# A change to a kernel

A Trainium2 kernel in Tile for eight cores. Each change is traced through the code before it is run; then its result is given, and at the end why.

## The inputs

From the reference program:

~~~python
D_MODEL = 1024
BATCH = 1
SEQ = 2048
DEPTH = 1
CHUNK = 64
QBLOCK = 128
EPS = 1e-6
NEG_INF = -1e30
DA_HEADS = 4
DA_QK_DIM = 64
DA_V_DIM = 128
DA_WIDTH = DA_HEADS * DA_V_DIM
GDN_HEADS = 4
GDN_K_DIM = 128
GDN_V_DIM = 128
GDN_WIDTH = GDN_HEADS * GDN_V_DIM
CONV_K = 4
GDN_CONV_DIM = 2 * GDN_HEADS * GDN_K_DIM + GDN_HEADS * GDN_V_DIM
N_BRANCH = 2
N_GROUPS = 4
EXPERTS_PER_GROUP = 8
N_EXPERTS = N_GROUPS * EXPERTS_PER_GROUP
TOP_K = 2
D_EXPERT = 512
MOE_BLOCK = 128
IN_SPLITS = [DA_HEADS * 2 * DA_QK_DIM, DA_HEADS * 2 * DA_QK_DIM, DA_HEADS * DA_V_DIM,
             GDN_HEADS * GDN_K_DIM, GDN_HEADS * GDN_K_DIM, GDN_HEADS * GDN_V_DIM, GDN_HEADS * GDN_V_DIM,
             GDN_HEADS, GDN_HEADS, N_BRANCH * D_MODEL]
D_IN = sum(IN_SPLITS)
kernel_name = 'hybrid_diffattn_gdn_hmoe_adaln'
~~~

The reference program's inputs, by name, type and shape, before any split over the cores:

~~~text
x: bfloat16 [1, 2048, 1024]
c: bfloat16 [1, 1024]
w_ada: bfloat16 [1, 1024, 6144]
b_ada: bfloat16 [1, 6144]
norm1_gain: bfloat16 [1, 1024]
w_in: bfloat16 [1, 1024, 5640]
da_q_norm: bfloat16 [1, 64]
da_k_norm: bfloat16 [1, 64]
da_lambda_q1: bfloat16 [1, 64]
da_lambda_k1: bfloat16 [1, 64]
da_lambda_q2: bfloat16 [1, 64]
da_lambda_k2: bfloat16 [1, 64]
da_out_norm: bfloat16 [1, 128]
gdn_conv: bfloat16 [1, 4, 1536]
gdn_a_log: bfloat16 [1, 4]
gdn_dt_bias: bfloat16 [1, 4]
gdn_out_norm: bfloat16 [1, 128]
w_branch_a: bfloat16 [1, 512, 1024]
w_branch_b: bfloat16 [1, 512, 1024]
w_out: bfloat16 [1, 1024, 1024]
norm2_gain: bfloat16 [1, 1024]
w_group: bfloat16 [1, 1024, 4]
b_group: bfloat16 [1, 4]
w_router: bfloat16 [1, 1024, 32]
b_router: bfloat16 [1, 32]
w1: bfloat16 [1, 32, 1024, 512]
w3: bfloat16 [1, 32, 1024, 512]
w2: bfloat16 [1, 32, 512, 1024]
~~~

## The kernel

This version passes the check below. Parts that the changes do not touch are left out, as marked.

~~~python
import math
import numpy as np
import ml_dtypes
import concourse.bass as bass
from concourse import mybir
from concourse.kernels.custom_comms import mesh
F = mybir.dt.float32
H = mybir.dt.float16
FR = mybir.dt.float32r
B = mybir.dt.bfloat16
I32 = mybir.dt.int32
U32 = mybir.dt.uint32
ACT = mybir.ActivationFunctionType
OP = mybir.AluOpType
AX = mybir.AxisListType
G8 = [list(range(8))]
EPS = 1e-6
def input_shard_spec():
    c8 = ("core_a", "core_b", "hbm")
    return {"w_ada": (None, None, c8), "b_ada": (None, c8)}
def _consts():
    i = np.arange(128)
# ... lines 23 to 40 left out
    m = np.zeros((8, 128, 256), np.float32)
    sl = np.zeros((8, 1, 4096), np.float32)
    kpos = (np.arange(8)[:, None, None] * 128 + np.arange(2)[None, :, None] * 1024 + np.arange(128)[None, None, :]).reshape(8, 256)
    for r in range(8):
        slope = 2.0 ** (-8.0 * (r // 2 + 1) / 4)
# ... lines 46 to 51 left out
        sl[r, 0] = row.reshape(-1)
# ... lines 53 to 62 left out
def kernel(tc, ins, outs):
    nc = tc.nc
    dbg = {o.name: o for o in outs[1:]}
    V, S, T, P = nc.vector, nc.scalar, nc.tensor, nc.gpsimd
    pid = nc.partition_id()
# ... lines 68 to 76 left out
    es = ExitStack()
    with es:
        pc = es.enter_context(tc.sbuf_pool(name="pc", bufs=1))
        ps = es.enter_context(tc.psum_pool(name="ps", bufs=1))
        def psum(shape, dt=F, tag="mm", name="pst"):
            return ps.tile(shape, dt, tag=tag, bufs={"mm": 4, "tp": 2, "at": 2}[tag], name=name)
        rows = pc.tile([96, 128], B, name="rows")
# ... lines 84 to 89 left out
        csb = pc.tile([128, 1280], B, name="csb")
        nc.sync.dma_start(csb[:], d_cb[:, :])
        wada = pm.tile([128, 8, 768], B, name="wada")
        wsrc = ins["w_ada"][0].rearrange("(k p) f -> p k f", p=128)
        for hh in range(2):
            nc.sync.dma_start(wada[:, hh * 4:hh * 4 + 4, :], wsrc[:, hh * 4:hh * 4 + 4, :])
        cst = pc.tile([128, 642], F, name="cst")
        nc.sync.dma_start(cst[:], d_cf[:, :])
        misc = pc.tile([128, 8], F, name="misc")
        nc.sync.dma_start(misc[:], d_misc[bass.ds(pid, 1), :, :].rearrange("o p f -> p (o f)"))
        xo = pc.tile([128, 2, 1024], B, name="xo")
        xh = pm.tile([8, 1024], B, name="xh")
# ... lines 102 to 113 left out
        identr = pc.tile([128, 128], FR, name="identr")
        V.tensor_copy(identr[:], identb)
        identh = pc.tile([128, 128], H, name="identh")
        V.tensor_copy(identh[:], identb)
        onesr = csb[:, 1024:1152]
        ones2r = pc.tile([128, 2], FR, name="ones2r")
        V.tensor_copy(ones2r[:], csb[:, 1024:1026])
        half2r = pc.tile([128, 2], FR, name="half2r")
        V.tensor_copy(half2r[:], cst[:, 640:642])
        negh = pc.tile([128, 1], F, name="negh")
        V.memset(negh[:], -0.5)
        def rsq(dst, src, eps):
            V.tensor_scalar(dst, src, eps, None, OP.add)
            P.tensor_tensor(dst, dst, negh[0:dst.shape[0], :].to_broadcast(list(dst.shape)), OP.pow)
        cols = pc.tile([128, 96], F, name="cols")
# ... lines 129 to 137 left out
        modc = pc.tile([128, 48], F, name="modc")
        th = pm.tile([128, 8], F, name="th")
        S.activation(th[:], cols[:, 0:8], ACT.Tanh, scale=0.5)
        sc = pm.tile([128, 8], F, name="sc")
        V.scalar_tensor_tensor(sc[:], th[:], 1.0, cols[:, 0:8], OP.add, OP.mult)
        V.tensor_scalar(sc[:], sc[:], 0.5, None, OP.mult)
        s2 = pm.tile([128, 8, 2], B, name="s2")
# ... lines 145 to 150 left out
        m6 = pm.tile([128, 6], F, name="m6")
        m12 = pm.tile([128, 12], F, name="m12")
# ... lines 153 to 156 left out
        m8 = pm.tile([128, 8, 6], F, name="m8")
        mesh.tile_mesh_allgather_device(tc, m8[:], m6[:], "R P F -> S P R F", replica_groups=G8)
        V.tensor_copy(modc[:], m8[:].rearrange("p r j -> p (r j)"))
        A1 = pc.tile([128, 8], F, name="A1")
        V.scalar_tensor_tensor(A1[:], modc[:, 8:16], 1.0, cols[:, 14:22], OP.add, OP.mult)
        V.tensor_scalar(A1[:], A1[:], 32.0, None, OP.mult)
        A2 = pc.tile([128, 8], F, name="A2")
        es_r = ExitStack()
        recv = es_r.enter_context(tc.sbuf_pool(name="recv", bufs=1))
        RA = recv.tile([97, 8, 512], FR, name="RA")
        RV = recv.tile([128, 8, 260], H, name="RV")
        RB = recv.tile([128, 8, 512], H, name="RB")
        RG = recv.tile([128, 8, 2], F, name="RG")
        zt = pc.tile([128, 2, 512], F, name="zt")
        gt = pc.tile([128, 2, 2048], H, name="gt")
        es_w = ExitStack()
        pw = es_w.enter_context(tc.sbuf_pool(name="pw", bufs=1))
        hT = pw.tile([128, 8, 2, 132], H, name="hT")
        def xnorm(dst, src, n):
            junk = pm.tile([128, 1024], F, tag="junk", bufs=1, name="junk")
            ss = pm.tile([128, 1], F, tag="ss", bufs=3, name="ss")
            S.activation(junk[0:n, :], src, ACT.Square, accum_out=ss[0:n, :])
            rsq(ss[0:n, :], ss[0:n, :], 1024 * EPS)
            S.activation(dst, src, ACT.Copy, scale=ss[0:n, 0:1])
        xn = pm.tile([128, 2, 1024], F, name="xn")
        xhn = pm.tile([8, 1024], F, name="xhn")
# ... lines 183 to 204 left out
        V.tensor_scalar(A2[:], A2[:], 32.0, None, OP.mult)
        es_m.close()
        pC = es.enter_context(tc.sbuf_pool(name="pC", bufs=1, side="right"))
        recvC = pC.tile([128, 8, 384], H, name="recvC")
        es_s = ExitStack()
        psnd = es_s.enter_context(tc.sbuf_pool(name="psnd", bufs=1, side="right"))
        def load_cols(c0, n=512):
            wf = pw.tile([128, 8, 512], B, tag="wf", bufs=6, name="wf")
            for hh in range(2):
                nc.sync.dma_start(wf[:, hh * 4:hh * 4 + 4, 0:n], w_in[hh * 512:(hh + 1) * 512, c0:c0 + n].rearrange("(k p) f -> p k f", p=128))
            return wf
        def tokmm(wf, n, t):
            pq = psum([128, 512], tag="mm")
            for k in range(8):
                T.matmul(pq[:, 0:n], hT[:, k, t, 4:132], wf[:, k, 0:n], start=(k == 0), stop=(k == 7))
            return pq
        sendB = psnd.tile([128, 8, 512], H, tag="send", name="sendB")
        sendG = psnd.tile([128, 8, 2], F, name="sendG")
        for sec in range(3):
            wf = load_cols(1536 + sec * 512)
            if sec < 2:
                psc = psum([128, 4, 2, 2], tag="tp")
                si4 = pw.tile([128, 4, 256], F, tag="si4", bufs=2, name="si4")
            for hd in range(4):
# ... lines 229 to 232 left out
                y = pw.tile([128, 2, 128], F, tag="y", bufs=2, name="y")
# ... lines 234 to 236 left out
                tt = pw.tile([128, 256], F, tag="tt", bufs=2, name="tt")
                yf = y[:].rearrange("p t f -> p (t f)")
                S.activation(tt[:], yf, ACT.Tanh, scale=0.5)
                if sec < 2:
                    V.scalar_tensor_tensor(si4[:, hd, :], tt[:], 1.0, yf, OP.add, OP.mult)
                    sq = pw.tile([128, 256], FR, tag="sq", bufs=2, name="sq")
# ... lines 243 to 245 left out
                else:
                    sv = pw.tile([128, 256], H, tag="sv", bufs=2, name="sv")
# ... lines 248 to 252 left out
            if sec < 2:
                rq = pw.tile([128, 8], F, tag="rq", bufs=2, name="rq")
                rsq(rq[:], psc[:, :, :, 0].rearrange("p h t -> p (h t)"), 4 * EPS)
                rqr = pw.tile([128, 8], FR, tag="rqr", bufs=2, name="rqr")
# ... lines 257 to 270 left out
        dta = pw.tile([128, 2, 4], B, name="dta")
        nc.sync.dma_start(dta[:, 0, :], ins["gdn_dt_bias"][0, :].partition_broadcast(128))
        nc.sync.dma_start(dta[:, 1, :], ins["gdn_a_log"][0, :].partition_broadcast(128))
        ea = pw.tile([128, 4], F, name="ea")
        S.activation(ea[:], dta[:, 1, :], ACT.Exp)
        bg = pw.tile([128, 2, 8], F, name="bg")
# ... lines 277 to 279 left out
        beta = pw.tile([128, 2, 4], F, name="beta")
        S.activation(beta[:], bg[:, :, 0:4], ACT.Tanh, scale=0.5)
        V.tensor_scalar(beta[:], beta[:], 0.5, 0.5, OP.mult, OP.add)
        zz = pw.tile([128, 2, 4], F, name="zz")
        for t in range(2):
            V.tensor_tensor(zz[:, t, :], bg[:, t, 4:8], dta[:, 0, :], OP.add)
        az = pw.tile([128, 2, 4], F, name="az")
# ... lines 287 to 297 left out
        sendV = psnd.tile([128, 8, 260], H, name="sendV")
# ... lines 299 to 309 left out
        sendQ = psnd.tile([64, 8, 512], FR, tag="send", name="sendQ")
        wqk = [load_cols(0), load_cols(512)]
        wfs = pw.tile([128, 8, 8, 2, 64], B, name="wfs")
        for qk in range(2):
            (V, P)[qk].tensor_copy(wfs[:, :, :, qk, :], wqk[qk][:].rearrange("p k (s d) -> p k s d", d=64))
        for g in range(2):
            raw4 = pw.tile([128, 4, 256], F, tag="si4", bufs=2, name="raw4")
            psc = psum([128, 4, 2, 2], tag="tp")
            for s in range(4):
# ... lines 319 to 323 left out
                sq = pw.tile([128, 256], FR, tag="sq", bufs=2, name="sq")
# ... lines 325 to 327 left out
            rq = pw.tile([128, 16], F, tag="rq", bufs=2, name="rq")
            rsq(rq[:], psc[:].rearrange("p s t e -> p (s t e)"), 64 * EPS)
            rqr = pw.tile([128, 16, 64], FR, tag="rqr2", bufs=1, name="rqr2")
# ... lines 331 to 343 left out
        for t in range(2):
            pq = tokmm(wf, 512, t)
            tt = pw.tile([128, 512], F, tag="tz", bufs=2, name="tz")
# ... lines 347 to 349 left out
        for c in range(4):
            wf = load_cols(3592 + c * 512)
            for t in range(2):
                pq = tokmm(wf, 512, t)
                tt = pw.tile([128, 512], F, tag="tz", bufs=2, name="tz")
                S.activation(tt[:], pq[:], ACT.Tanh, scale=0.5)
                V.tensor_scalar(gt[:, t, c * 512:(c + 1) * 512], tt[:], 0.5, 0.5, OP.mult, OP.add)
        es_w.close()
        nlam = pc.tile([128, 1], F, name="nlam")
        with tc.sbuf_pool(name="plam", bufs=1) as pl:
            lt = pl.tile([128, 4, 64], B, name="lt")
            for n, nm in enumerate(("da_lambda_q1", "da_lambda_k1", "da_lambda_q2", "da_lambda_k2")):
                nc.sync.dma_start(lt[:, n, :], ins[nm][0, :].partition_broadcast(128))
            pr = pl.tile([128, 2, 64], F, name="pr")
            V.tensor_tensor(pr[:], lt[:, 0::2, :], lt[:, 1::2, :], OP.mult)
            sm = pl.tile([128, 2], F, name="sm")
            V.tensor_reduce(sm[:], pr[:], AX.X, OP.add)
            ex = pl.tile([128, 2], F, name="ex")
# ... lines 368 to 378 left out
        sendC = psnd.tile([128, 8, 384], H, tag="send", name="sendC")
# ... lines 380 to 383 left out
        be, gg = RG[:, :, 0], RG[:, :, 1]
        gcl = pg.tile([128, 16], F, name="gcl")
        gc, gl = gcl[:, 0:8], gcl[:, 8:16]
        onesf = pg.tile([128, 128], F, name="onesf")
        V.memset(onesf[:], 1.0)
        gh = pg.tile([128, 2, 8], F, name="gh")
        for a in range(2):
            V.tensor_scalar(gh[:, a, :], gg, hm[a], None, OP.mult)
        ggc = pg.tile([128, 8], F, name="ggc")
# ... lines 393 to 397 left out
        egl = pg.tile([128, 2, 8], F, name="egl")
        V.tensor_copy(gcl[:], p1[:, 0:16])
        S.activation(egl[:].rearrange("p a t -> p (a t)"), p1[:, 16:32], ACT.Exp)
        ngc = pg.tile([128, 8], F, name="ngc")
        V.tensor_scalar(ngc[:], gc, -1.0, None, OP.mult)
        egc = pg.tile([128, 8], F, name="egc")
        S.activation(egc[:], gc, ACT.Exp)
        bex = pg.tile([128, 8], F, name="bex")
        V.tensor_tensor(bex[:], be, egc[:], OP.mult)
        kdx = pg.tile([128, 8], F, name="kdx")
        V.tensor_tensor(kdx[:], gl, gc, OP.subtract)
        S.activation(kdx[:], kdx[:], ACT.Exp)
        QD = pg.tile([128, 8, 128], FR, name="QD")
        KV = pg.tile([128, 8, 256], FR, name="KV")
        QK = pg.tile([128, 8, 128], FR, name="QK")
        kd = pg.tile([128, 8, 128], FR, name="kd")
        TT = pg.tile([128, 8, 128], FR, name="TT")
        es_g2 = ExitStack()
        pg2 = es_g2.enter_context(tc.sbuf_pool(name="pg2", bufs=1, side="right"))
        LT = pg2.tile([128, 8, 128], F, name="LT")
        Tm = pg2.tile([128, 8, 128], FR, name="Tm")
# ... lines 419 to 421 left out
        for t in range(8):
# ... lines 423 to 427 left out
            er = pg2.tile([128, 128], F, tag="er", bufs=2, name="er")
            S.activation(er[:], pgc[:, 0:128], ACT.Exp)
            DT = pg2.tile([128, 128], F, tag="DT", bufs=2, name="DT")
# ... lines 431 to 441 left out
        for n in range(6):
            for q4 in range(2):
                sl4 = slice(q4 * 4, q4 * 4 + 4)
                LM = pg2.tile([128, 4, 128], FR, tag="LM", bufs=2, name="LM")
# ... lines 446 to 449 left out
                X = pg2.tile([128, 4, 128], FR, tag="X", bufs=2, name="X")
# ... lines 451 to 462 left out
        uu = pg3.tile([128, 8, 128], FR, name="uu")
        uh = pg3.tile([128, 8, 2, 128], FR, name="uh")
        AT = pg3.tile([128, 16, 128], FR, name="AT")
        G = pg3.tile([128, 8, 128], FR, name="G")
        St = pg3.tile([128, 17, 256], FR, name="St")
        for t in range(8):
            pu = psum([128, 256], tag="mm")
            T.matmul(pu[:], TT[:, t, :], KV[:, t, :], start=True, stop=True)
            w2 = pg3.tile([128, 2, 128], FR, tag="w2", bufs=2, name="w2")
            wf_ = pg3.tile([128, 128], FR, tag="wf_", bufs=2, name="wf_")
# ... lines 473 to 491 left out
        SE = pg3.tile([128, 8, 128], F, name="SE")
# ... lines 493 to 503 left out
        Sin = pg3.tile([128, 128], FR, name="Sin")
# ... lines 505 to 511 left out
        with tc.sbuf_pool(name="pat", bufs=1) as pt_:
            am = pt_.tile([128, 256], B, name="am")
            nc.sync.dma_start(am[:], d_cm[bass.ds(pid, 1), :, :].rearrange("o p f -> p (o f)"))
            mx = pt_.tile([128, 16, 4], F, name="mx")
            nm = pt_.tile([128, 16], F, name="nm")
            V.memset(mx[:], -3e38)
            def grp(n, off, c, m):
                t, r0 = c // 2, (c % 2) * 4
                return RA[0:n, r0:r0 + m, off + t * 128:off + t * 128 + 128]
            for g in range(4):
# ... lines 522 to 534 left out
                nr = pt_.tile([4, 128], FR, tag="nr", bufs=2, name="nr")
                V.tensor_copy(nr[:], ptr[:])
                nc.sync.dma_start(grp(97, 0, g, 4)[96:97].bitcast(F), nr[:].bitcast(F))
                PT = []
                for kt in range(4 * g + 4):
# ... lines 540 to 545 left out
                    e = pt_.tile([128, 512], H, tag="PT%d" % (kt % 16), bufs=1, name="PT")
                    S.activation(e[:, d * 128:512], pq[:, d * 128:512], ACT.Exp)
                    PT.append(e)
                for rr_ in range(4):
# ... lines 550 to 553 left out
                    il = pt_.tile([128, 1], F, tag="il", bufs=3, name="il")
# ... lines 555 to 559 left out
        es_s.close()
        es_r.close()
        if "d_C" in dbg:
            nc.sync.dma_start(dbg["d_C"][:, :, :], recvC[:])
        if "stop2" in dbg:
            return
        d_y = nc.dram_tensor("d_y", [2048, 1024], B)
        zr = pc.tile([128, 1024], B, name="zr")
        V.memset(zr[:], 0.0)
        for hh in range(4):
            nc.sync.dma_start(d_y[hh * 512:(hh + 1) * 512, :].rearrange("(c p) f -> p c f", p=128), zr[:].unsqueeze(1).to_broadcast([128, 4, 1024]))
        rall = pc.tile([128, 8, 8], F, name="rall")
        gidx = pc.tile([128, 4], U32, name="gidx")
        px1 = es.enter_context(tc.sbuf_pool(name="px1", bufs=1))
        x1 = px1.tile([128, 2, 1024], F, name="x1")
        g2b = px1.tile([128, 1024], F, name="g2b")
        d_h = nc.dram_tensor("d_h", [256, 1024], B)
        d_hall = nc.dram_tensor("d_hall", [2048, 1024], B)
        d_yr = nc.dram_tensor("d_yr", [2048, 1024], B)
        d_o = nc.dram_tensor("d_o", [256, 1024], B)
        d_oall = nc.dram_tensor("d_oall", [2048, 1024], B)
        with tc.sbuf_pool(name="po", bufs=1) as po_:
            def loadw(ap, kk, name):
                wb = po_.tile([128, kk, 1024], B, name=name)
                nc.sync.dma_start(wb[:], ap.rearrange("(k p) f -> p k f", p=128))
                return wb
            wa = loadw(ins["w_branch_a"][0], 4, "wa")
            wbb = loadw(ins["w_branch_b"][0], 4, "wbb")
            wo = loadw(ins["w_out"][0], 8, "wo")
            g1b = po_.tile([128, 1024], F, name="g1b")
            for dst, c0 in ((g1b, 16), (g2b, 40)):
                for hh in range(2):
                    pb = psum([128, 512], tag="mm")
                    for k in range(4):
                        T.matmul(pb[:, k * 128:(k + 1) * 128], modc[:, c0 + hh * 4 + k:c0 + hh * 4 + k + 1].to_broadcast([128, 128]), ident, start=True, stop=True)
                    V.tensor_copy(dst[:, hh * 512:(hh + 1) * 512], pb[:])
            wr = po_.tile([128, 8, 36], B, name="wr")
            nc.scalar.dma_start(wr[:, :, 0:32], ins["w_router"][0].rearrange("(k p) f -> p k f", p=128))
            nc.scalar.dma_start(wr[:, :, 32:36], ins["w_group"][0].rearrange("(k p) f -> p k f", p=128))
            wrf = po_.tile([128, 8, 36], F, name="wrf")
            V.tensor_copy(wrf[:], wr[:])
            rb = po_.tile([128, 36], B, name="rb")
            nc.scalar.dma_start(rb[:, 0:32], ins["b_router"][0, :].partition_broadcast(128))
            nc.scalar.dma_start(rb[:, 32:36], ins["b_group"][0, :].partition_broadcast(128))
            oaT = po_.tile([128, 4, 256], H, name="oaT")
            obT = po_.tile([128, 4, 256], H, name="obT")
            rv = recvC[:].rearrange("p (h m) f -> p h m f", m=2)
            for t in range(2):
                oa = po_.tile([128, 4, 128], F, tag="oa", bufs=2, name="oa")
                V.scalar_tensor_tensor(oa[:], rv[:, :, 1, t * 128:t * 128 + 128], nlam[:, 0:1], rv[:, :, 0, t * 128:t * 128 + 128], OP.mult, OP.add)
                ob = po_.tile([128, 4, 128], F, tag="ob", bufs=2, name="ob")
                V.tensor_copy(ob[:], rv[:, :, t, 256:384])
                ss = po_.tile([128, 8], F, tag="ss8", bufs=2, name="ss8")
                sq = po_.tile([128, 8, 128], F, tag="sq8", bufs=1, name="sq8")
# ... lines 614 to 617 left out
                fin = po_.tile([128, 8], F, tag="fin", bufs=2, name="fin")
# ... lines 619 to 629 left out
            mT = po_.tile([128, 8, 256], H, name="mT")
            for t in range(2):
                mg = po_.tile([128, 1024], H, tag="mg", bufs=2, name="mg")
                for c in range(2):
# ... lines 634 to 639 left out
                    tmp = po_.tile([128, 512], F, tag="tmp", bufs=2, name="tmp")
# ... lines 641 to 648 left out
            h2T = po_.tile([128, 8, 256], F, name="h2T")
            xb = po_.tile([128, 2, 1024], B, name="xb")
            pay = po_.tile([128, 2, 4], F, name="pay")
            gxf = po_.tile([128, 4], F, name="gxf")
            for t in range(2):
# ... lines 654 to 660 left out
                junk = po_.tile([128, 1024], B, tag="junk2", bufs=2, name="junk2")
                ss = po_.tile([128, 1], F, tag="ssx", bufs=2, name="ssx")
                S.activation(junk[:], x1[:, t, :], ACT.Square, accum_out=ss[:])
                rsq(ss[:], ss[:], 1024 * EPS)
                xn2 = po_.tile([128, 1024], F, tag="xn2", bufs=1, name="xn2")
                S.activation(xn2[:], x1[:, t, :], ACT.Copy, scale=ss[:, 0:1])
                V.tensor_copy(xb[:, t, :], xn2[:])
                for hh in range(2):
                    pt = psum([128, 4, 128], tag="tp")
                    for k in range(4):
                        T.transpose(pt[:, k, :], xn2[:, (hh * 4 + k) * 128:(hh * 4 + k + 1) * 128], ident)
                    for k in range(4):
                        kk = hh * 4 + k
# ... lines 674 to 677 left out
                lg = po_.tile([128, 36], F, tag="lg", bufs=2, name="lg")
                V.tensor_tensor(lg[:], pl_[:], rb[:], OP.add)
                sm = po_.tile([128, 12], F, tag="rsm", bufs=2, name="rsm")
# ... lines 681 to 687 left out
                v8 = po_.tile([128, 8], F, tag="v8", bufs=2, name="v8")
                i8 = po_.tile([128, 8], U32, tag="i8", bufs=2, name="i8")
# ... lines 690 to 698 left out
                e7 = po_.tile([128, 2], U32, tag="e7", bufs=2, name="e7")
# ... lines 700 to 702 left out
            pidx = po_.tile([128, 1], F, name="pidx")
            V.tensor_copy(pidx[:], csb[:, 1168:1169])
            V.tensor_scalar(gxf[:], gxf[:], pidx[:, 0:1], None, OP.add)
            V.tensor_copy(gidx[:], gxf[:])
            nc.sync.dma_start(d_h[:, :].rearrange("(t p) f -> p t f", p=128), xb[:])
            mesh.tile_mesh_allgather_device(tc, rall[:], pay[:].rearrange("p t f -> p (t f)"), "R P F -> S P R F", replica_groups=G8)
            mesh.tile_mesh_allgather_device(tc, d_hall[:, :], d_h[:, :], replica_groups=G8)
        if "d_x1" in dbg:
            nc.sync.dma_start(dbg["d_x1"][:, :, :], x1[:])
            nc.sync.dma_start(dbg["d_rall"][:, :, :], rall[:])
        if "stop3" in dbg:
            return
        NB = 8
        with tc.sbuf_pool(name="pe", bufs=1) as pe:
            w1 = pe.tile([128, 32, 512], B, name="w1")
            w3 = pe.tile([128, 32, 512], B, name="w3")
            w2 = pe.tile([128, 16, 1024], B, name="w2")
            for j in range(4):
                nc.sync.dma_start(w1[:, j * 8:(j + 1) * 8, :], ins["w1"][0, bass.ds(pid + 8 * j, 1), :, :].rearrange("o (k p) f -> p (o k) f", p=128))
                nc.scalar.dma_start(w3[:, j * 8:(j + 1) * 8, :], ins["w3"][0, bass.ds(pid + 8 * j, 1), :, :].rearrange("o (k p) f -> p (o k) f", p=128))
                nc.sync.dma_start(w2[:, j * 4:(j + 1) * 4, :], ins["w2"][0, bass.ds(pid + 8 * j, 1), :, :].rearrange("o (k p) f -> p (o k) f", p=128))
            rl = rall[:].rearrange("p r (t f) -> p (r t) f", f=4)
            M4 = pe.tile([128, 4, 16], F, name="M4")
            tmpm = pe.tile([128, 16], F, name="tmpm")
            wt = pe.tile([128, 16], F, name="wt")
            V.memset(wt[:], 0.0)
            for j in range(4):
# ... lines 730 to 732 left out
                for msk, wcol in ((M4[:, j, :], 2), (tmpm[:], 3)):
                    tw = pe.tile([128, 16], F, tag="tw", bufs=2, name="tw")
# ... lines 735 to 737 left out
            onesf = pe.tile([128, 128], F, name="onesf2")
# ... lines 739 to 743 left out
            tot = pe.tile([128, 64], F, name="tot")
            V.tensor_copy(tot[:], pp[:, 64:128])
            d0 = pe.tile([128, 4, 16], F, name="d0")
            V.memset(d0[:], 1.0)
            V.memset(d0[:, :, 0:1], 0.0)
            inc = pe.tile([128, 4, 16], F, name="inc")
            V.tensor_tensor_scan(inc[:].rearrange("p j t -> p (j t)"), d0[:].rearrange("p j t -> p (j t)"), tot[:], 0.0, OP.mult, OP.add)
            nblk = pe.tile([128, 4], F, name="nblk")
            cmpt = pe.tile([128, 4, 16], F, name="cmpt")
            thr = pe.tile([128, 16], F, name="thr")
# ... lines 754 to 756 left out
            bend = pe.tile([128, 4], F, name="bend")
            one4 = pe.tile([128, 4], F, name="one4")
            V.memset(one4[:], 1.0)
            V.tensor_tensor_scan(bend[:], one4[:], nblk[:], 0.0, OP.mult, OP.add)
            bst = pe.tile([128, 4], F, name="bst")
            V.tensor_tensor(bst[:], bend[:], nblk[:], OP.subtract)
            V.tensor_scalar(bst[:], bst[:], 128.0, None, OP.mult)
            pos = pe.tile([128, 4, 16], F, name="pos")
# ... lines 765 to 769 left out
            gs = pe.tile([128, 16], F, name="gs")
            V.tensor_reduce(gs[:], pos[:].rearrange("p j t -> p t j"), AX.X, OP.add)
            V.tensor_scalar(gs[:], gs[:], -1.0, None, OP.add)
            bex_ = pe.tile([128, 20, 4], F, name="bex_")
            V.tensor_tensor(bex_[:], cst[:, 512:532].unsqueeze(2).to_broadcast([128, 20, 4]), bend[:].unsqueeze(1).to_broadcast([128, 20, 4]), OP.is_ge)
            be_ = pe.tile([128, 24], F, name="be_")
            V.tensor_reduce(be_[:, 0:20], bex_[:], AX.X, OP.add)
            V.tensor_scalar(be_[:, 0:20], be_[:, 0:20], 3.0, None, OP.min)
            V.tensor_scalar(be_[:, 20:21], bend[:, 3:4], float(-NB), 0.0, OP.add, OP.max)
            bei = pe.tile([128, 24], I32, name="bei")
            V.tensor_copy(bei[:, 0:21], be_[:, 0:21])
            vals = pe.tile([128, 16, 5], B, name="vals")
            V.tensor_copy(vals[:, :, 0], csb[:, 1152:1168])
            V.tensor_copy(vals[:, :, 1], csb[:, 1168:1169].to_broadcast([128, 16]))
            V.tensor_copy(vals[:, :, 2], wt[:])
            V.tensor_tensor(vals[:, :, 3], wt[:], vals[:, :, 2], OP.subtract)
            V.memset(vals[:, :, 4], 1.0)
            iob = pe.tile([128, 128], B, name="iob")
            V.tensor_copy(iob[:], cst[:, 512:640])
            def block(b, dyn=None):
                sh = pe.tile([128, 16], B, tag="sh", bufs=2, name="sh")
                if dyn is None:
                    V.tensor_scalar(sh[:], gs[:], float(-128 * b), None, OP.add)
                    ev = nc.values_load(bei[0:1, b:b + 1], engines=[mybir.EngineType.PE], min_val=0, max_val=3, skip_runtime_bounds_check_because="clamped to 0..3 above")
                else:
                    V.tensor_tensor(sh[:], gs[:], dyn[0].to_broadcast([128, 16]), OP.add)
                    ev = dyn[1]
                OH = pe.tile([128, 16, 128], B, tag="OH", bufs=2, name="OH")
                V.tensor_tensor(OH[:], iob[:].unsqueeze(1).to_broadcast([128, 16, 128]), sh[:].unsqueeze(2).to_broadcast([128, 16, 128]), OP.is_equal)
                pv = psum([128, 8], tag="tp")
                for t in range(16):
                    T.matmul(pv[:, 0:5], OH[:, t, :], vals[:, t, :], start=(t == 0), stop=(t == 15))
                sl = pe.tile([128, 8], F, tag="sl", bufs=3, name="sl")
                V.tensor_copy(sl[:, 0:5], pv[:, 0:5])
                V.tensor_scalar(sl[:, 5:6], sl[:, 0:1], 128.0, sl[:, 1:2], OP.mult, OP.add)
                V.tensor_scalar(sl[:, 6:7], sl[:, 4:5], -4096.0, 4096.0, OP.mult, OP.add)
                V.tensor_tensor(sl[:, 6:7], sl[:, 6:7], sl[:, 5:6], OP.add)
                V.tensor_tensor(sl[:, 7:8], sl[:, 2:3], sl[:, 3:4], OP.add)
                si = pe.tile([128, 2], U32, tag="si", bufs=3, name="si")
                V.tensor_copy(si[:], sl[:, 5:7])
                xg = pe.tile([128, 1024], B, tag="xg", bufs=2, name="xg")
                P.indirect_dma_start(out=xg[:], out_offset=None, in_=d_hall[:, :], in_offset=bass.IndirectOffsetOnAxis(ap=si[:, 0:1], axis=0))
                xT = pe.tile([128, 8, 128], B, tag="xT", bufs=2, name="xT")
                pt = psum([128, 8, 128], B, tag="tp")
                for k in range(8):
                    T.transpose(pt[:, k, :], xg[:, k * 128:(k + 1) * 128], identb)
                for k in range(8):
                    if k % 2:
                        V.tensor_scalar(xT[:, k, :], pt[:, k, :], A2[:, k:k + 1], modc[:, 24 + k:25 + k], OP.mult, OP.add)
                    else:
                        S.activation(xT[:, k, :], pt[:, k, :], ACT.Identity, scale=A2[:, k:k + 1], bias=modc[:, 24 + k:25 + k])
                p1 = psum([128, 512], tag="mm")
                p3 = psum([128, 512], tag="mm")
                for k in range(8):
                    T.matmul(p1[:], xT[:, k, :], w1[:, bass.ds(ev * 8 + k, 1), :].rearrange("p o f -> p (o f)"), start=(k == 0), stop=(k == 7))
                    T.matmul(p3[:], xT[:, k, :], w3[:, bass.ds(ev * 8 + k, 1), :].rearrange("p o f -> p (o f)"), start=(k == 0), stop=(k == 7))
                th = pe.tile([128, 512], F, tag="th", bufs=2, name="th")
                S.activation(th[:], p1[:], ACT.Silu)
                hid = pe.tile([128, 512], B, tag="hid", bufs=2, name="hid")
                V.tensor_tensor(hid[:], th[:], p3[:], OP.mult)
                pt2 = psum([128, 4, 128], B, tag="tp")
                for k in range(4):
                    T.transpose(pt2[:, k, :], hid[:, k * 128:(k + 1) * 128], identb)
                hT2 = pe.tile([128, 4, 128], B, tag="hT2", bufs=2, name="hT2")
                V.tensor_copy(hT2[:], pt2[:])
                yo = pe.tile([128, 1024], B, tag="yo", bufs=2, name="yo")
                for c in range(2):
                    py = psum([128, 512], tag="mm")
                    for k in range(4):
                        T.matmul(py[:], hT2[:, k, :], w2[:, bass.ds(ev * 4 + k, 1), c * 512:(c + 1) * 512].rearrange("p o f -> p (o f)"), start=(k == 0), stop=(k == 3))
                    S.activation(yo[:, c * 512:(c + 1) * 512], py[:], ACT.Copy, scale=sl[:, 7:8])
                P.indirect_dma_start(out=d_y[:, :], out_offset=bass.IndirectOffsetOnAxis(ap=si[:, 1:2], axis=0), in_=yo[:], in_offset=None, bounds_check=2047, oob_is_err=False)
            for b in range(NB):
                block(b)
            nx = nc.values_load(bei[0:1, 20:21], min_val=0, max_val=19 - NB, skip_runtime_bounds_check_because="at most 19 blocks hold 2048 slots of 4 experts")
            boff = pe.tile([128, 1], F, name="boff")
            V.memset(boff[:], float(-128 * NB))
            with tc.For_i(0, nx, 1) as iv:
                ev = nc.values_load(bei[0:1, bass.ds(iv + NB, 1)], engines=[mybir.EngineType.PE], min_val=0, max_val=3, skip_runtime_bounds_check_because="clamped to 0..3 above")
                block(None, (boff[:, 0:1], ev))
                V.tensor_scalar(boff[:], boff[:], -128.0, None, OP.add)
            mesh.tile_mesh_alltoall_device(tc, d_yr[:, :].rearrange("(s p j) f -> p s (j f)", s=8, p=128), d_y[:, :].rearrange("(s p j) f -> p s (j f)", s=8, p=128), "R P S F -> S P R F", replica_groups=G8)
        with tc.sbuf_pool(name="pf", bufs=1) as pf:
            ob_ = pf.tile([128, 2, 1024], B, name="ob_")
            for t in range(2):
                ya = pf.tile([128, 1024], B, tag="ya", bufs=2, name="ya")
                yb = pf.tile([128, 1024], B, tag="yb", bufs=2, name="yb")
                for n, yy in ((0, ya), (1, yb)):
                    P.indirect_dma_start(out=yy[:], out_offset=None, in_=d_yr[:, :], in_offset=bass.IndirectOffsetOnAxis(ap=gidx[:, 2 * t + n:2 * t + n + 1], axis=0))
                ys = pf.tile([128, 1024], F, tag="ys", bufs=2, name="ys")
                V.tensor_tensor(ys[:], ya[:], yb[:], OP.add)
                V.tensor_tensor(ys[:], ys[:], g2b[:], OP.mult)
                V.tensor_tensor(ob_[:, t, :], ys[:], x1[:, t, :], OP.add)
            nc.sync.dma_start(d_o[:, :].rearrange("(t p) f -> p t f", p=128), ob_[:])
            mesh.tile_mesh_allgather_device(tc, d_oall[:, :], d_o[:, :], replica_groups=G8)
            for t in range(2):
                nc.sync.dma_start(outs[0][0][t * 1024:(t + 1) * 1024, :].rearrange("(r p) f -> r (p f)", r=8), d_oall[:, :].rearrange("(r t p) f -> t r (p f)", r=8, t=2)[t])
~~~

## The check

Each version is built for the chip and then run in the instruction-level simulator with its race detector on. The run must end, and the outputs must be finite and agree with the reference within bounds. A version can fail by a data race, a semaphore race, a deadlock, NaN or inf, wrong values, a read of memory that it has not written, or a refusal by the build. The simulator fills memory that was never written with NaN and refuses most reads of bytes that still belong to an earlier tile. Tile gives a tile its slot at its first write; tiles of one tag take their slots in the order in which the code first writes them, while other ready work may be reordered; a deadlock over slots is found when the kernel is built.

## Change 1, to the kernel above

~~~diff
--- before.py
+++ after.py
@@ -38,6 +38,7 @@
     b[:, 1024:1152] = 1.0
     b[:, 1152:1168] = i[None, :16]
     b[:, 1168] = i
+    b[:, 1169:1185] = (np.arange(16) % 2) * 8 + np.arange(16) // 2
     m = np.zeros((8, 128, 256), np.float32)
     sl = np.zeros((8, 1, 4096), np.float32)
     kpos = (np.arange(8)[:, None, None] * 128 + np.arange(2)[None, :, None] * 1024 + np.arange(128)[None, None, :]).reshape(8, 256)
@@ -204,8 +205,12 @@
         V.scalar_tensor_tensor(A2[:], modc[:, 32:40], 1.0, cols[:, 22:30], OP.add, OP.mult)
         V.tensor_scalar(A2[:], A2[:], 32.0, None, OP.mult)
         es_m.close()
-        pC = es.enter_context(tc.sbuf_pool(name="pC", bufs=1, side="right"))
+        es_o = ExitStack()
+        pC = es_o.enter_context(tc.sbuf_pool(name="pC", bufs=1, side="right"))
         recvC = pC.tile([128, 8, 384], H, name="recvC")
+        wa = pC.tile([128, 4, 1024], B, name="wa")
+        wbb = pC.tile([128, 4, 1024], B, name="wbb")
+        wo = pC.tile([128, 8, 1024], B, name="wo")
         es_s = ExitStack()
         psnd = es_s.enter_context(tc.sbuf_pool(name="psnd", bufs=1, side="right"))
         def load_cols(c0, n=512):
@@ -355,6 +360,15 @@
                 S.activation(tt[:], pq[:], ACT.Tanh, scale=0.5)
                 V.tensor_scalar(gt[:, t, c * 512:(c + 1) * 512], tt[:], 0.5, 0.5, OP.mult, OP.add)
         es_w.close()
+        for wt_, nm_, kk in ((wa, "w_branch_a", 4), (wbb, "w_branch_b", 4), (wo, "w_out", 8)):
+            nc.sync.dma_start(wt_[:], ins[nm_][0].rearrange("(k p) f -> p k f", p=128))
+        d_y = [nc.dram_tensor("d_y%d" % c, [2048, 512], B) for c in range(2)]
+        d_yr = [nc.dram_tensor("d_yr%d" % c, [2048, 512], B) for c in range(2)]
+        zr = pc.tile([128, 512], B, name="zr")
+        V.memset(zr[:], 0.0)
+        for c in range(2):
+            for hh in range(2):
+                nc.sync.dma_start(d_y[c][hh * 1024:(hh + 1) * 1024, :].rearrange("(c p) f -> p c f", p=128), zr[:].unsqueeze(1).to_broadcast([128, 8, 512]))
         nlam = pc.tile([128, 1], F, name="nlam")
         with tc.sbuf_pool(name="plam", bufs=1) as pl:
             lt = pl.tile([128, 4, 64], B, name="lt")
@@ -563,29 +577,24 @@
             nc.sync.dma_start(dbg["d_C"][:, :, :], recvC[:])
         if "stop2" in dbg:
             return
-        d_y = nc.dram_tensor("d_y", [2048, 1024], B)
-        zr = pc.tile([128, 1024], B, name="zr")
-        V.memset(zr[:], 0.0)
-        for hh in range(4):
-            nc.sync.dma_start(d_y[hh * 512:(hh + 1) * 512, :].rearrange("(c p) f -> p c f", p=128), zr[:].unsqueeze(1).to_broadcast([128, 4, 1024]))
         rall = pc.tile([128, 8, 8], F, name="rall")
         gidx = pc.tile([128, 4], U32, name="gidx")
         px1 = es.enter_context(tc.sbuf_pool(name="px1", bufs=1))
         x1 = px1.tile([128, 2, 1024], F, name="x1")
         g2b = px1.tile([128, 1024], F, name="g2b")
-        d_h = nc.dram_tensor("d_h", [256, 1024], B)
+        d_h = [nc.dram_tensor("d_h%d" % t, [128, 1024], B) for t in range(2)]
         d_hall = nc.dram_tensor("d_hall", [2048, 1024], B)
-        d_yr = nc.dram_tensor("d_yr", [2048, 1024], B)
-        d_o = nc.dram_tensor("d_o", [256, 1024], B)
-        d_oall = nc.dram_tensor("d_oall", [2048, 1024], B)
-        with tc.sbuf_pool(name="po", bufs=1) as po_:
-            def loadw(ap, kk, name):
-                wb = po_.tile([128, kk, 1024], B, name=name)
-                nc.sync.dma_start(wb[:], ap.rearrange("(k p) f -> p k f", p=128))
-                return wb
-            wa = loadw(ins["w_branch_a"][0], 4, "wa")
-            wbb = loadw(ins["w_branch_b"][0], 4, "wbb")
-            wo = loadw(ins["w_out"][0], 8, "wo")
+        d_o = [nc.dram_tensor("d_o%d" % c, [256, 512], B) for c in range(2)]
+        d_oall = [nc.dram_tensor("d_oall%d" % c, [2048, 512], B) for c in range(2)]
+        pwm = es.enter_context(tc.sbuf_pool(name="pwm", bufs=1))
+        gate_ = pwm.tile([128, 2], H, name="gate_")
+        nc.sync.dma_start(gate_[:, 0:2], recvC[:, 7, 382:384])
+        w1 = pwm.tile([128, 32, 512], B, name="w1")
+        w3 = pwm.tile([128, 32, 512], B, name="w3")
+        for j in range(4):
+            nc.sync.dma_start(w1[:, j * 8:(j + 1) * 8, :], ins["w1"][0, bass.ds(pid + 8 * j, 1), :, :].rearrange("o (k p) f -> p (o k) f", p=128))
+            nc.sync.dma_start(w3[:, j * 8:(j + 1) * 8, :], ins["w3"][0, bass.ds(pid + 8 * j, 1), :, :].rearrange("o (k p) f -> p (o k) f", p=128))
+        with tc.sbuf_pool(name="po", bufs=1, side="right") as po_:
             g1b = po_.tile([128, 1024], F, name="g1b")
             for dst, c0 in ((g1b, 16), (g2b, 40)):
                 for hh in range(2):
@@ -665,6 +674,8 @@
                 xn2 = po_.tile([128, 1024], F, tag="xn2", bufs=1, name="xn2")
                 S.activation(xn2[:], x1[:, t, :], ACT.Copy, scale=ss[:, 0:1])
                 V.tensor_copy(xb[:, t, :], xn2[:])
+                nc.sync.dma_start(d_h[t][:, :], xb[:, t, :])
+                mesh.tile_mesh_allgather_device(tc, d_hall[t * 1024:(t + 1) * 1024, :], d_h[t][:, :], replica_groups=G8)
                 for hh in range(2):
                     pt = psum([128, 4, 128], tag="tp")
                     for k in range(4):
@@ -704,22 +715,19 @@
             V.tensor_copy(pidx[:], csb[:, 1168:1169])
             V.tensor_scalar(gxf[:], gxf[:], pidx[:, 0:1], None, OP.add)
             V.tensor_copy(gidx[:], gxf[:])
-            nc.sync.dma_start(d_h[:, :].rearrange("(t p) f -> p t f", p=128), xb[:])
             mesh.tile_mesh_allgather_device(tc, rall[:], pay[:].rearrange("p t f -> p (t f)"), "R P F -> S P R F", replica_groups=G8)
-            mesh.tile_mesh_allgather_device(tc, d_hall[:, :], d_h[:, :], replica_groups=G8)
+        es_o.close()
         if "d_x1" in dbg:
             nc.sync.dma_start(dbg["d_x1"][:, :, :], x1[:])
             nc.sync.dma_start(dbg["d_rall"][:, :, :], rall[:])
         if "stop3" in dbg:
             return
         NB = 8
-        with tc.sbuf_pool(name="pe", bufs=1) as pe:
-            w1 = pe.tile([128, 32, 512], B, name="w1")
-            w3 = pe.tile([128, 32, 512], B, name="w3")
+        with tc.sbuf_pool(name="pe", bufs=1, side="right") as pe:
             w2 = pe.tile([128, 16, 1024], B, name="w2")
+            gate2 = pe.tile([1, 2], B, name="gate2")
+            nc.sync.dma_start(gate2[:], d_hall[2047:2048, 1022:1024])
             for j in range(4):
-                nc.sync.dma_start(w1[:, j * 8:(j + 1) * 8, :], ins["w1"][0, bass.ds(pid + 8 * j, 1), :, :].rearrange("o (k p) f -> p (o k) f", p=128))
-                nc.scalar.dma_start(w3[:, j * 8:(j + 1) * 8, :], ins["w3"][0, bass.ds(pid + 8 * j, 1), :, :].rearrange("o (k p) f -> p (o k) f", p=128))
                 nc.sync.dma_start(w2[:, j * 4:(j + 1) * 4, :], ins["w2"][0, bass.ds(pid + 8 * j, 1), :, :].rearrange("o (k p) f -> p (o k) f", p=128))
             rl = rall[:].rearrange("p r (t f) -> p (r t) f", f=4)
             M4 = pe.tile([128, 4, 16], F, name="M4")
@@ -778,37 +786,43 @@
             V.tensor_scalar(be_[:, 20:21], bend[:, 3:4], float(-NB), 0.0, OP.add, OP.max)
             bei = pe.tile([128, 24], I32, name="bei")
             V.tensor_copy(bei[:, 0:21], be_[:, 0:21])
-            vals = pe.tile([128, 16, 5], B, name="vals")
+            vals = pe.tile([128, 16, 6], B, name="vals")
             V.tensor_copy(vals[:, :, 0], csb[:, 1152:1168])
-            V.tensor_copy(vals[:, :, 1], csb[:, 1168:1169].to_broadcast([128, 16]))
-            V.tensor_copy(vals[:, :, 2], wt[:])
-            V.tensor_tensor(vals[:, :, 3], wt[:], vals[:, :, 2], OP.subtract)
-            V.memset(vals[:, :, 4], 1.0)
-            iob = pe.tile([128, 128], B, name="iob")
-            V.tensor_copy(iob[:], cst[:, 512:640])
-            def block(b, dyn=None):
-                sh = pe.tile([128, 16], B, tag="sh", bufs=2, name="sh")
-                if dyn is None:
-                    V.tensor_scalar(sh[:], gs[:], float(-128 * b), None, OP.add)
-                    ev = nc.values_load(bei[0:1, b:b + 1], engines=[mybir.EngineType.PE], min_val=0, max_val=3, skip_runtime_bounds_check_because="clamped to 0..3 above")
-                else:
-                    V.tensor_tensor(sh[:], gs[:], dyn[0].to_broadcast([128, 16]), OP.add)
-                    ev = dyn[1]
-                OH = pe.tile([128, 16, 128], B, tag="OH", bufs=2, name="OH")
-                V.tensor_tensor(OH[:], iob[:].unsqueeze(1).to_broadcast([128, 16, 128]), sh[:].unsqueeze(2).to_broadcast([128, 16, 128]), OP.is_equal)
-                pv = psum([128, 8], tag="tp")
-                for t in range(16):
-                    T.matmul(pv[:, 0:5], OH[:, t, :], vals[:, t, :], start=(t == 0), stop=(t == 15))
-                sl = pe.tile([128, 8], F, tag="sl", bufs=3, name="sl")
-                V.tensor_copy(sl[:, 0:5], pv[:, 0:5])
-                V.tensor_scalar(sl[:, 5:6], sl[:, 0:1], 128.0, sl[:, 1:2], OP.mult, OP.add)
-                V.tensor_scalar(sl[:, 6:7], sl[:, 4:5], -4096.0, 4096.0, OP.mult, OP.add)
-                V.tensor_tensor(sl[:, 6:7], sl[:, 6:7], sl[:, 5:6], OP.add)
-                V.tensor_tensor(sl[:, 7:8], sl[:, 2:3], sl[:, 3:4], OP.add)
-                si = pe.tile([128, 2], U32, tag="si", bufs=3, name="si")
-                V.tensor_copy(si[:], sl[:, 5:7])
-                xg = pe.tile([128, 1024], B, tag="xg", bufs=2, name="xg")
-                P.indirect_dma_start(out=xg[:], out_offset=None, in_=d_hall[:, :], in_offset=bass.IndirectOffsetOnAxis(ap=si[:, 0:1], axis=0))
+            V.tensor_copy(vals[:, :, 1], csb[:, 1169:1185])
+            V.tensor_copy(vals[:, :, 2], csb[:, 1168:1169].to_broadcast([128, 16]))
+            V.tensor_copy(vals[:, :, 3], wt[:])
+            V.tensor_tensor(vals[:, :, 4], wt[:], vals[:, :, 3], OP.subtract)
+            V.memset(vals[:, :, 5], 1.0)
+            gi_ = pe.tile([128, 3, 16], I32, name="gi_")
+            V.tensor_copy(gi_[:, 0, :], gs[:])
+            V.tensor_single_scalar(gi_[:, 1, :], gi_[:, 0, :], 127, OP.bitwise_and)
+            V.tensor_single_scalar(gi_[:, 2, :], gi_[:, 0, :], 7, OP.arith_shift_right)
+            sb_ = pe.tile([128, 2, 16], F, name="sb_")
+            V.tensor_copy(sb_[:], gi_[:, 1:3, :])
+            bq = pe.tile([128, 16, 20], B, name="bq")
+            V.tensor_tensor(bq[:], cst[:, 512:532].unsqueeze(1).to_broadcast([128, 16, 20]), sb_[:, 1, :].unsqueeze(2).to_broadcast([128, 16, 20]), OP.is_equal)
+            vb = pe.tile([128, 16, 20, 6], B, name="vb")
+            P.tensor_tensor(vb[:], bq[:].unsqueeze(3).to_broadcast([128, 16, 20, 6]), vals[:].unsqueeze(2).to_broadcast([128, 16, 20, 6]), OP.mult)
+            OH = pe.tile([128, 16, 128], B, name="OH")
+            V.tensor_tensor(OH[:], cst[:, 512:640].unsqueeze(1).to_broadcast([128, 16, 128]), sb_[:, 0, :].unsqueeze(2).to_broadcast([128, 16, 128]), OP.is_equal)
+            pv = psum([128, 120], tag="tp")
+            for t in range(16):
+                T.matmul(pv[:], OH[:, t, :], vb[:, t, :, :].rearrange("p b v -> p (b v)"), start=(t == 0), stop=(t == 15))
+            sl = pe.tile([128, 20, 6], F, name="sl")
+            V.tensor_copy(sl[:], pv[:].rearrange("p (b v) -> p b v", v=6))
+            fx = pe.tile([128, 4, 20], F, name="fx")
+            V.scalar_tensor_tensor(fx[:, 0, :], sl[:, :, 1], 128.0, sl[:, :, 2], OP.mult, OP.add)
+            V.scalar_tensor_tensor(fx[:, 1, :], sl[:, :, 0], 128.0, sl[:, :, 2], OP.mult, OP.add)
+            V.tensor_scalar(fx[:, 3, :], sl[:, :, 5], -4096.0, 4096.0, OP.mult, OP.add)
+            V.tensor_tensor(fx[:, 1, :], fx[:, 1, :], fx[:, 3, :], OP.add)
+            V.tensor_tensor(fx[:, 2, :], sl[:, :, 3], sl[:, :, 4], OP.add)
+            ix = pe.tile([128, 2, 20], U32, name="ix")
+            V.tensor_copy(ix[:], fx[:, 0:2, :])
+            def gather(gcol):
+                xg = pe.tile([128, 1024], B, tag="xg", bufs=NB, name="xg")
+                P.indirect_dma_start(out=xg[:], out_offset=None, in_=d_hall[:, :], in_offset=bass.IndirectOffsetOnAxis(ap=gcol, axis=0))
+                return xg
+            def up(xg, ev):
                 xT = pe.tile([128, 8, 128], B, tag="xT", bufs=2, name="xT")
                 pt = psum([128, 8, 128], B, tag="tp")
                 for k in range(8):
@@ -822,45 +836,63 @@
                 p3 = psum([128, 512], tag="mm")
                 for k in range(8):
                     T.matmul(p1[:], xT[:, k, :], w1[:, bass.ds(ev * 8 + k, 1), :].rearrange("p o f -> p (o f)"), start=(k == 0), stop=(k == 7))
+                for k in range(8):
                     T.matmul(p3[:], xT[:, k, :], w3[:, bass.ds(ev * 8 + k, 1), :].rearrange("p o f -> p (o f)"), start=(k == 0), stop=(k == 7))
                 th = pe.tile([128, 512], F, tag="th", bufs=2, name="th")
                 S.activation(th[:], p1[:], ACT.Silu)
                 hid = pe.tile([128, 512], B, tag="hid", bufs=2, name="hid")
                 V.tensor_tensor(hid[:], th[:], p3[:], OP.mult)
+                return hid
+            def turn(hid):
                 pt2 = psum([128, 4, 128], B, tag="tp")
                 for k in range(4):
                     T.transpose(pt2[:, k, :], hid[:, k * 128:(k + 1) * 128], identb)
-                hT2 = pe.tile([128, 4, 128], B, tag="hT2", bufs=2, name="hT2")
+                hT2 = pe.tile([128, 4, 128], B, tag="hT2", bufs=NB, name="hT2")
                 V.tensor_copy(hT2[:], pt2[:])
-                yo = pe.tile([128, 1024], B, tag="yo", bufs=2, name="yo")
+                return hT2
+            def down(hT2, ev, c, wcol, scol):
+                py = psum([128, 512], tag="at")
+                for k in range(4):
+                    T.matmul(py[:], hT2[:, k, :], w2[:, bass.ds(ev * 4 + k, 1), c * 512:(c + 1) * 512].rearrange("p o f -> p (o f)"), start=(k == 0), stop=(k == 3))
+                yo = pe.tile([128, 512], B, tag="yo", bufs=6, name="yo")
+                S.activation(yo[:], py[:], ACT.Copy, scale=wcol)
+                P.indirect_dma_start(out=d_y[c][:, :], out_offset=bass.IndirectOffsetOnAxis(ap=scol, axis=0), in_=yo[:], in_offset=None, bounds_check=2047, oob_is_err=False)
+            load_ev = lambda col: nc.values_load(col, engines=[mybir.EngineType.PE], min_val=0, max_val=3, skip_runtime_bounds_check_because="clamped to 0..3 above")
+            xgs = [gather(ix[:, 0, b:b + 1]) for b in range(NB)]
+            evs, hTs, prev = [], [], None
+            for b in range(NB):
+                evs.append(load_ev(bei[0:1, b:b + 1]))
+                hid = up(xgs[b], evs[b])
+                if prev is not None:
+                    hTs.append(turn(prev))
+                prev = hid
+            hTs.append(turn(prev))
+            nx = nc.values_load(bei[0:1, 20:21], min_val=0, max_val=19 - NB, skip_runtime_bounds_check_because="at most 19 blocks hold 2048 slots of 4 experts")
+            with tc.For_i(0, nx, 1) as iv:
+                ev = load_ev(bei[0:1, bass.ds(iv + NB, 1)])
+                ixd = pe.tile([128, 2], U32, tag="ixd", bufs=2, name="ixd")
+                V.tensor_copy(ixd[:].unsqueeze(2), ix[:, :, bass.ds(iv + NB, 1)])
+                fxd = pe.tile([128, 1], F, tag="fxd", bufs=2, name="fxd")
+                V.tensor_copy(fxd[:], fx[:, 2, bass.ds(iv + NB, 1)])
+                hTd = turn(up(gather(ixd[:, 0:1]), ev))
                 for c in range(2):
-                    py = psum([128, 512], tag="mm")
-                    for k in range(4):
-                        T.matmul(py[:], hT2[:, k, :], w2[:, bass.ds(ev * 4 + k, 1), c * 512:(c + 1) * 512].rearrange("p o f -> p (o f)"), start=(k == 0), stop=(k == 3))
-                    S.activation(yo[:, c * 512:(c + 1) * 512], py[:], ACT.Copy, scale=sl[:, 7:8])
-                P.indirect_dma_start(out=d_y[:, :], out_offset=bass.IndirectOffsetOnAxis(ap=si[:, 1:2], axis=0), in_=yo[:], in_offset=None, bounds_check=2047, oob_is_err=False)
-            for b in range(NB):
-                block(b)
-            nx = nc.values_load(bei[0:1, 20:21], min_val=0, max_val=19 - NB, skip_runtime_bounds_check_because="at most 19 blocks hold 2048 slots of 4 experts")
-            boff = pe.tile([128, 1], F, name="boff")
-            V.memset(boff[:], float(-128 * NB))
-            with tc.For_i(0, nx, 1) as iv:
-                ev = nc.values_load(bei[0:1, bass.ds(iv + NB, 1)], engines=[mybir.EngineType.PE], min_val=0, max_val=3, skip_runtime_bounds_check_because="clamped to 0..3 above")
-                block(None, (boff[:, 0:1], ev))
-                V.tensor_scalar(boff[:], boff[:], -128.0, None, OP.add)
-            mesh.tile_mesh_alltoall_device(tc, d_yr[:, :].rearrange("(s p j) f -> p s (j f)", s=8, p=128), d_y[:, :].rearrange("(s p j) f -> p s (j f)", s=8, p=128), "R P S F -> S P R F", replica_groups=G8)
-        with tc.sbuf_pool(name="pf", bufs=1) as pf:
-            ob_ = pf.tile([128, 2, 1024], B, name="ob_")
-            for t in range(2):
-                ya = pf.tile([128, 1024], B, tag="ya", bufs=2, name="ya")
-                yb = pf.tile([128, 1024], B, tag="yb", bufs=2, name="yb")
-                for n, yy in ((0, ya), (1, yb)):
-                    P.indirect_dma_start(out=yy[:], out_offset=None, in_=d_yr[:, :], in_offset=bass.IndirectOffsetOnAxis(ap=gidx[:, 2 * t + n:2 * t + n + 1], axis=0))
-                ys = pf.tile([128, 1024], F, tag="ys", bufs=2, name="ys")
-                V.tensor_tensor(ys[:], ya[:], yb[:], OP.add)
-                V.tensor_tensor(ys[:], ys[:], g2b[:], OP.mult)
-                V.tensor_tensor(ob_[:, t, :], ys[:], x1[:, t, :], OP.add)
-            nc.sync.dma_start(d_o[:, :].rearrange("(t p) f -> p t f", p=128), ob_[:])
-            mesh.tile_mesh_allgather_device(tc, d_oall[:, :], d_o[:, :], replica_groups=G8)
-            for t in range(2):
-                nc.sync.dma_start(outs[0][0][t * 1024:(t + 1) * 1024, :].rearrange("(r p) f -> r (p f)", r=8), d_oall[:, :].rearrange("(r t p) f -> t r (p f)", r=8, t=2)[t])
+                    down(hTd, ev, c, fxd[:, 0:1], ixd[:, 1:2])
+            for c in range(2):
+                for b in range(NB):
+                    down(hTs[b], evs[b], c, fx[:, 2, b:b + 1], ix[:, 1, b:b + 1])
+                mesh.tile_mesh_alltoall_device(tc, d_yr[c][:, :].rearrange("(s p j) f -> p s (j f)", s=8, p=128), d_y[c][:, :].rearrange("(s p j) f -> p s (j f)", s=8, p=128), "R P S F -> S P R F", replica_groups=G8)
+                for t in range(2):
+                    ya = pe.tile([128, 512], B, tag="ya", bufs=2, name="ya")
+                    yb = pe.tile([128, 512], B, tag="yb", bufs=2, name="yb")
+                    for n, yy in ((0, ya), (1, yb)):
+                        P.indirect_dma_start(out=yy[:], out_offset=None, in_=d_yr[c][:, :], in_offset=bass.IndirectOffsetOnAxis(ap=gidx[:, 2 * t + n:2 * t + n + 1], axis=0))
+                    ys = pe.tile([128, 512], F, tag="ys", bufs=2, name="ys")
+                    cs = slice(c * 512, (c + 1) * 512)
+                    V.tensor_tensor(ys[:], ya[:], yb[:], OP.add)
+                    V.tensor_tensor(ys[:], ys[:], g2b[:, cs], OP.mult)
+                    ob_ = pe.tile([128, 512], B, tag="ob_", bufs=2, name="ob_")
+                    V.tensor_tensor(ob_[:], ys[:], x1[:, t, cs], OP.add)
+                    nc.sync.dma_start(d_o[c][t * 128:(t + 1) * 128, :], ob_[:])
+                mesh.tile_mesh_allgather_device(tc, d_oall[c][:, :], d_o[c][:, :], replica_groups=G8)
+                for t in range(2):
+                    nc.sync.dma_start(outs[0][0][t * 1024:(t + 1) * 1024, c * 512:(c + 1) * 512].rearrange("(r p) f -> r p f", r=8), d_oall[c][:, :].rearrange("(r t p) f -> t r p f", r=8, t=2)[t])
~~~

### Trace

1. Hunks, in the diff's order.
 - `_consts`: bf16 columns 1169:1185 of `b` get `(i % 2) * 8 + i // 2`.
 - `pC` moves into `es_o` and gains `wa`, `wbb`, `wo` (8192 + 8192 + 16384 bytes a partition).
 - After `es_w.close()`: three weight DMAs, and `d_y`, `d_yr` as two 512-column halves, with `zr` halved.
 - `d_h`, `d_o`, `d_oall` are split. Left pool `pwm` holds `gate_`, `w1`, `w3`. `po` goes to the right side.
 - The `d_hall` allgather is done per `t`, inside the loop over `t`.
 - `es_o.close()` is added; `pe` goes to the right side; `gate2` is new.
 - Dispatch is done once for 20 blocks: `vals` with 6 columns, `gi_`, `sb_`, `bq`, `vb`, `OH`, `pv`, `sl`, `fx`, `ix`.
 - `block` becomes `gather`, `up`, `turn`, `down`, with tags `xg` (8), `hT2` (8), `yo` (6), and `py` on tag `at`. The tail runs per column half.

2. Row numbering. `mesh.tile_mesh_allgather_device(tc, d_hall[t * 1024:(t + 1) * 1024, :], d_h[t][:, :], ...)` puts rank r, partition p at row t·1024 + r·128 + p. The table index of a token tile is i = 2r + t, from `rearrange("p r (t f) -> p (r t) f", f=4)`. The new constant gives t·8 + r: i = 0 gives 0, i = 5 (r=2, t=1) gives 10, i = 15 gives 15. Times 128 plus p, that is the row written. Column 0 keeps i for the `d_y` row r·256 + t·128 + p, as the all-to-all wants. `_consts` is partly left out, but the diff's context shows the new line standing after the 1168 line and directly before `m = np.zeros`. All values are at most 15, exact in bf16.

3. Stack order on the right side: `pC`, then `psnd` above it, `es_s.close()`, `po` above `pC`, `po` ends, `es_o.close()`, then `pe`. On the left, `es_w` and `es_r` are closed before `px1` and `pwm`. Last-in-first-out holds on both sides.

4. Space while `pw` is open, from the printed tiles, in bytes a partition.
 - `pc`: 256+2560+2592+32+4096+512+256+96+384+192+64+4096+8192+32+1024+256+32 = 24672.
 - `pw`: 4224 + 49152 + 8192 + 2048·3 + 1024 + 192 + 224 + 16384 + 4096 + 4096 = 93728.
 - `recv`: 16384+4160+8192+64 = 28800. `psnd`: 16384+64+4160 = 20608. `pC`: 6144+32768 = 38912.
 - The sum is 206720, against about 208 KiB, the usable size the Trainium skill's SBUF page gives. It fits by about 6,100 bytes, unless a left-out line holds a large tile.
 - In `po`: 24672 + 12288 + about 65570 + 38912 + roughly 57 KiB for `po` is near 200000. In `pe` the left side is about 102500 and `pe` about 97000. Both fit.

5. Gates. `nc.sync.dma_start(gate_[:, 0:2], recvC[:, 7, 382:384])` copies float16 to float16 and reads `recvC` after its exchange. `gate2` reads the last row of `d_hall`, which the allgather for t = 1 writes. Does either wait on something issued later? Both producers stand earlier in the code, so no cycle arises.

6. Dispatch numbers. A token not on this core has `gs` = -1 on the printed path (sum of `pos`, then `-1.0`; the lines that mask `pos` are left out). Then `bitwise_and` gives 127 and the arithmetic shift gives -1. Does slot 127 receive a false token? `OH` has a one there, but `bq` compares -1 with 0..19 and is zero, so `vb` is zero and nothing is added. For `gs` = 300: 300 & 127 = 44 and 300 >> 7 = 2, so block 2, slot 44. An empty slot has all six sums zero: gather row 0, scatter row 4096, beyond `bounds_check=2047`, dropped. A filled slot adds -4096 + 4096 = 0.

7. Operands. `vb[:]` on GpSimd has three free dimensions, [16,20,6], with step 0 on one in each input; the Trainium skill's page on DVE scalar operands names the two-tensor layout as three 3-D patterns, and the partition dimension is carried apart, so three fit. All three operands are in SBUF, as GpSimd needs. `pv` is 120 fp32 columns, 480 bytes, one bank, and its 16 matmuls form one group with `start` at t = 0. Writers precede readers: `bq` and `vals` before `vb`, `fx[:, 3, :]` before its add, `ix` after `fx[:, 0:2, :]`.

8. Tag `xg`, 8 slots. `xgs = [gather(...) for b in range(NB)]` fills slots 0 to 7. The static loop's `up(xgs[b], evs[b])` reads each in its eight transposes. The ninth tile is the gather inside `For_i`. Slot 0 was last read by `up` for b = 0, before the loop, so it is free in time. This tag closes.

9. Tag `hT2`, 8 slots, by the same method. `turn` contains `hT2 = pe.tile([128, 4, 128], B, tag="hT2", bufs=NB, name="hT2")` with NB = 8.
 - Static loop: b = 0 makes no `turn`; b = 1 turns block 0, first write to slot 0; b = 4 turns block 3, slot 3; b = 7 turns block 6, slot 6. The following `hTs.append(turn(prev))` turns block 7, slot 7. All eight slots are now taken.
 - Who reads them? Only `down(hTs[b], evs[b], c, ...)`, in `for c in range(2): for b in range(NB):`, which stands after the `For_i`. Block 0's tile is read at c = 0 and again at c = 1.
 - Between them: `hTd = turn(up(gather(ixd[:, 0:1]), ev))` inside `tc.For_i(0, nx, 1)`. Its `V.tensor_copy(hT2[:], pt2[:])` is the ninth first write of the tag.

10. Can that ninth write get a slot? A tile is released after all its accessors. The earliest to go, slot 0, needs `down(hTs[0], evs[0], 1, ...)`, which follows the loop in code order. Could those matmuls move ahead of the loop? The loop is a run-time loop with its own body and back edge, and the `down` calls belong to the straight code after it; they cannot enter the body. Nor can the loop be passed over at build time: `nx` is loaded from `bei` at run time, so the body is always built. The ninth `hT2` therefore waits for a release that comes after the loop, and the code after the loop waits for the loop. That is a cycle. The older kernel had no such hold: its `hT2` with `bufs=2` was consumed within the same `block` call.

11. Remaining tags. `yo` with 6 slots is released by its own scatter. `hid` with 2 slots: `prev` and the current one, `turn(prev)` follows in the same trip. `py` on tag `at` uses two slots, each freed by the `S.activation`. `tp` with 2 slots is freed by the copies. PSUM stays at 4 + 2 + 2 = 8 banks. `d_y[c]` is zeroed before the scatters. The output slices map d_oall row r·256 + t·128 + p to t·1024 + r·128 + p, as before.

12. Weighing. Numbering, dispatch, PSUM and space close on the printed lines. The `hT2` count does not: eight tiles are held across `For_i` and a ninth is needed inside it, on every schedule and independently of the data. The forecast is a slot deadlock found while the kernel is built. A space refusal from tiles in left-out lines ranks far below.

Verdict before the run: it deadlocks (chance of passing: 4 in 100).

### Result

The version deadlocked.

~~~text
concourse.bass_interp.DeadlockException: Deadlock detected!
Tile hT2_3450 (needed by I-3382, BassTileLoopBlock from kernel.py::871) is waiting for a slot of tag 'hT2' (without tag= or offset=, a tile's tag is its name) of pool 'pe' (bufs=8); all of that tag's slots are held by hT2_3066, hT2_3116, hT2_3166, hT2_3216, hT2_3266, hT2_3316, hT2_3366, hT2_3373.
If the tiles on a line above must be live at the same time, raise bufs= for their tag or give some of them another tag.
Core 0, ins I-3473, InstMatmult from kernel.py::856 deadlocked waiting for instruction I-3463, InstMatmult from kernel.py::856 to start in instruction I-3473
Core 0, ins I-3474, InstMatmult from kernel.py::856 deadlocked waiting for instruction I-3463, InstMatmult from kernel.py::856 to start in instruction I-3474
Core 0, ins I-3478, InstActivation from kernel.py::858 deadlocked waiting for instruction I-3476, InstMatmult from kernel.py::856 to complete in instruction I-3478
Core 0, ins I-3478, InstActivation from kernel.py::858 deadlocked waiting for instruction I-3468, InstActivation from kernel.py::858 to start in instruction I-3478
Core 0, ins I-3478, InstActivation from kernel.py::858 deadlocked waiting for instruction I-3463, InstMatmult from /
~~~

## Trying a fix

Steps 9 and 10 found this fault: hT2_3450, wanted by the loop block I-3382, is the ninth tile, and the eight holders hT2_3066 to hT2_3373 await the later `down` calls. The repair needs a ninth slot; one count in `turn` supplies it. The message's last line is cut.

~~~diff
--- before.py
+++ after.py
@@ -848,5 +848,5 @@
                 for k in range(4):
                     T.transpose(pt2[:, k, :], hid[:, k * 128:(k + 1) * 128], identb)
-                hT2 = pe.tile([128, 4, 128], B, tag="hT2", bufs=NB, name="hT2")
+                hT2 = pe.tile([128, 4, 128], B, tag="hT2", bufs=NB + 1, name="hT2")
                 V.tensor_copy(hT2[:], pt2[:])
                 return hT2
~~~

Eight static tiles and the loop's one fill nine slots, so nothing in the body waits for code after it. `xg`, `hid`, `yo` and the PSUM tags are released before or inside the loop. The slot adds 1024 bytes a partition to about 199500, under about 208 KiB. The remaining risk is a hidden second fault: eight `evs` values stay live on PE across the loop, and the split exchanges have not run yet. A pass is likelier than not. Chance of passing: 77 in 100.

The patched version passed the check.

The run confirms that a ninth `hT2` slot closes the fault and, with `xg` still at `bufs=NB`, that `xg` needs no extra slot; the patched version was not run on a chip. The pass also clears, for this check, the `evs` and split-exchange risks named in the forecast. It does not measure the space total. The patch cures the fault, adds no order, and gives up only 1024 bytes a partition.

## Why change 1 failed

The message states the rule: tiles that must be live at once need more `bufs` or another tag. A run-time loop is placed as one block. Its ninth `hT2` could only get a slot from the `down` calls written after the loop. Those calls fill `py` tiles of tag `at`, and the loop body's own `down` fills tiles of that tag first. Tiles of one tag are first written in code order, so the later calls cannot be placed ahead of the loop. Before the change each `hT2` was read out within its own `block` call, so two slots served both the static blocks and the loop.

On a chip. The build stops while the instructions are being ordered, so no program exists and nothing reaches a chip.

The trace in hindsight. The deciding work is step 9, which counts the held tiles, and step 10, which closes the cycle. Step 10's reason is too broad, though: standing after the loop in the code does not by itself hold work back, since other ready work may be reordered. Here the order of the tag `at` holds the later `down` calls behind the loop. Step 8's finding that tag `xg` closes is borne out by the pass, since its count was left alone. Step 4's space sum, recounted, is 24672 + 93728 + 28800 + 20608 + 38912 = 206720; it and the `po` and `pe` estimates rest partly on left-out lines, as does step 6 on how `pos` is masked. The patched version keeps the dispatch, row numbering and pools, and adds only one `hT2` slot to `pe`, so it settles those doubts for the check.

To carry over. When tiles of one tag are kept across a run-time loop for readers that cannot be placed before it, count those tiles, add the tiles that the loop body uses under that tag, and compare with `bufs`.
